# A change to a kernel

A Trainium2 kernel in raw Bass. Each change is traced through the code before it is run; then its result is given, and at the end why.

## The inputs

From the reference program:

~~~python
D_MODEL = 1024
BATCH = 1
SEQ = 512
DEPTH = 1
D_MIX = D_MODEL
ATT_HEADS = 8
ATT_HEAD_DIM = 64
ATT_WIDTH = ATT_HEADS * ATT_HEAD_DIM
DILATED_PATTERNS = ((128, 1), (512, 4), (2048, 16))
Q_BLOCK = 128
ROPE_THETA = 10000.0
GLA_HEADS = 4
GLA_KEY_DIM = 64
GLA_VAL_DIM = 128
GLA_KEY_WIDTH = GLA_HEADS * GLA_KEY_DIM
GLA_VAL_WIDTH = GLA_HEADS * GLA_VAL_DIM
GLA_GATE_RANK = 16
GLA_GATE_NORMALIZER = 16.0
GLA_CHUNK = 64
IN_SPLITS = (ATT_WIDTH, ATT_WIDTH, ATT_WIDTH, GLA_KEY_WIDTH, GLA_KEY_WIDTH,
             GLA_VAL_WIDTH, GLA_VAL_WIDTH, GLA_GATE_RANK)
D_IN = sum(IN_SPLITS)
N_EXPERTS = 32
TOP_K = 4
D_FF = D_MODEL
SWIGLU_LIMIT = 7.0
SWIGLU_ALPHA = 1.702
MOE_BLOCK = 128
NORM_EPS = 1e-6
N_MOD = 6
CHUNK = 64
D_MIX_2 = D_MODEL
D_POOL = D_MIX_2 // 2
POOL_WINDOWS = (2, 4, 8, 16)
N_POOL_GROUPS = len(POOL_WINDOWS)
POOL_GROUP = D_POOL // N_POOL_GROUPS
D_RWKV = D_MIX_2 - D_POOL
RWKV_HEAD = 64
N_RWKV_HEADS = D_RWKV // RWKV_HEAD
DECAY_LORA = 64
def setup_inputs(seed=0):
    out = dict(first_inputs(seed))
    for name, value in second_inputs(seed + 1).items():
        if name != "x":
            out[name + "_2"] = value
    return out
def setup_inputs(seed=0):
    import zlib
    import numpy as np
    out = dict(_drawn_inputs(seed))
    spreads = {}
    factors = {'b_gate_up': 6.79,
     'b_down': 8.0,
     'g_post_ffn': 3.218,
     'pool_scale_2': 3.828,
     'a0_2': 3.377,
     'k_k_2': 7.205,
     'k_a_2': 2.739,
     'gn_gain_2': 3.206,
     'gn_bias_2': 7.855}
    for name, (base, spread) in spreads.items():
        noise = np.random.default_rng([zlib.crc32(name.encode()), seed]).standard_normal(out[name].shape)
        drawn = base * np.exp(spread * noise) if base else spread * noise
        out[name] = __import__('jax').numpy.asarray(drawn.astype(out[name].dtype))
    for name, factor in factors.items():
        out[name] = (out[name] * factor).astype(out[name].dtype)
    return out
~~~

## The kernel

This version passes the check below. Parts that the changes do not touch are left out, as marked.

~~~python
from contextlib import ExitStack
import numpy as np
# ... lines 3 to 8 stand in the diff
ACT = mybir.ActivationFunctionType
AX = mybir.AxisListType
P = 128
S = 512
NT = S // P
D = 1024
KT = D // P
# ... lines 16 to 20 left out
QG, KG, VG, RG, LR = 1536, 1792, 2048, 2560, 3072
NE, TOPK = 32, 4
# ... lines 23 to 28 stand in the diff
LIMIT, ALPHA = 7.0, 1.702
CH = 64
D_IN2 = 3200
NF2 = D_IN2 // P
LOG_DECAY = float(np.exp(-0.5))
# ... lines 34 to 36 left out
IDENT, ONES, BLOCK, CUM, SUF, BEFORE, LT, LE = range(8)
# ... lines 38 to 40 left out
def square_constants():
    i = np.arange(P)[:, None]
    j = np.arange(P)[None, :]
    same = i // CH == j // CH
# ... lines 45 to 59 left out
def attention_constant():
# ... lines 61 to 66 left out
    return np.ascontiguousarray(m.reshape(NT, P, S).transpose(1, 0, 2))
def rope_constant():
    half = DA // 2
    freq = (10000.0 ** (-np.arange(half, dtype=np.float32) / half)).astype(np.float32)
    ang = np.arange(S, dtype=np.float32)[:, None] * freq[None, :]
# ... lines 72 to 84 stand in the diff
    return np.ascontiguousarray(np.broadcast_to(m, (P, 4, 16)))
class Chain:
    def __init__(self, sem):
        self.sem, self.n = sem, 0
    def on(self, eng):
        def chained(ins):
            self.n += 1
            ins.then_inc(self.sem, 1)
            eng.wait_ge(self.sem, self.n)
        return chained
class Core:
    def __init__(self, nc, ctx, dram):
        self.nc, self.ctx, self.d = nc, ctx, dram
        self.sb = lambda n, s, dt=F32, at=None: (at or ctx).enter_context(nc.sbuf_tensor(n, s, dt))
        self.sem = lambda n: ctx.enter_context(nc.semaphore(n))
        self.pp = [ctx.enter_context(nc.psum_tensor(f"banks{j}", [P, 1024], F32)) for j in range(4)]
# ... lines 101 to 108 left out
        def sem(name):
            own.append(self.nc.alloc_semaphore(name))
            return own[-1]
        ctx.callback(give_back)
        return sem
    def bank(self, n):
        return self.pp[n // 2][:, (n % 2) * 512:(n % 2) * 512 + 512]
def flat(ap):
    return ap.rearrange("p a b -> p (a b)")
def stage_front(k, front):
    nc, d = k.nc, k.d
    k.x = k.sb("x", [P, NT, D])
    k.eps = k.sb("eps", [P, 2])
    k.gate2 = k.sb("gate2", [P, D])
    k.sq = k.sb("sq", [P, NSQ_KEPT, P])
# ... lines 124 to 130 stand in the diff
        sb = lambda n, s, dt=F32: k.sb(n, s, dt, at=ctx)
        sem = k.stage_semaphores(ctx)
        hT = sb("hT", [P, KT, S])
        stage = sb("stage", [P, 3, KT, 512])
# ... lines 135 to 164 left out
        with nc.Block() as block:
            @block.sync
            def _(sp):
                sp.dma_start(col[:], d["cols"][:, C0:C0 + KT]).then_inc(small_in, 16)
# ... lines 169 to 308 left out
        sb = lambda n, s, dt=F32: k.sb(n, s, dt, at=ctx)
        sem = k.stage_semaphores(ctx)
        log_count = sb("log_count", [P, NT, S])
        zeros = sb("zero_rows", [P, D])
        table = sb("rope_table", [P, NT, 2, 2, half])
# ... lines 314 to 322 left out
        const_in = sem("attn_const_in")
# ... lines 324 to 453 left out
def linear_attention(k):
# ... lines 455 to 457 left out
    with ExitStack() as ctx:
        sb = lambda n, s, dt=F32: k.sb(n, s, dt, at=ctx)
        sem = k.stage_semaphores(ctx)
# ... lines 461 to 476 left out
        const_in = sem("gla_const_in")
# ... lines 478 to 497 left out
        with nc.Block() as block:
# ... lines 499 to 615 left out
            def _(dve):
# ... lines 617 to 633 left out
                dve.tensor_tensor(kl[:], k.proj[:, :, KG:KG + KW], part(2), ALU.mult).then_inc(qk_ready, 1)
                mask = k.sq[:, LE, :].bitcast(U32).unsqueeze(1).broadcast_to([P, HG // 2, P])
                dve.wait_ge(grow_ready, 4)
                for t in range(NT):
# ... lines 638 to 645 left out
                    for c in range(2):
                        n = 2 * t + c
                        if n + 1 < NCH:
                            for p in range(2):
                                ins = dve.scalar_tensor_tensor(
# ... lines 651 to 654 left out
                            dve.sem_inc(state_ready, 1)
# ... lines 656 to 668 left out
def stage_router(k, front):
    nc, d = k.nc, k.d
    with ExitStack() as ctx:
        sb = lambda n, s, dt=F32: k.sb(n, s, dt, at=ctx)
        sem = k.stage_semaphores(ctx)
        turned = sb("catT", [P, KT, S])
        h2 = sb("h2", [P, NT, D])
        scaled = sb("scaled", [P, D])
        junk = sb("router_junk", [P, D])
        sumsq = sb("router_sumsq", [P, 2, NT])
# ... lines 679 to 685 stand in the diff
        top = sb("top", [P, NT, 8])
        index = sb("index", [P, NT, 8], U32)
        indexf = sb("indexf", [P, NT, 8])
        onehot = sb("onehot", [P, NT, TOPK, NE])
        work = sb("route_work", [P, NT, TOPK, NE])
        chosen = sb("chosen", [P, NT, NE])
# ... lines 692 to 702 stand in the diff
        y_ps = sem("y_ps")
# ... lines 704 to 706 left out
        y_read = sem("y_read")
# ... lines 708 to 719 left out
        dest_ready = sem("dest_ready")
# ... lines 721 to 723 left out
        with nc.Block() as block:
            @block.sync
# ... lines 726 to 735 stand in the diff
                    sp.dma_start(d["h2"][t * P:(t + 1) * P, :], h2[:, t, :]).then_inc(h2_out, 16)
                sp.wait_ge(h2_out, 16 * NT)
            @block.gpsimd
            def _(pool):
                pool.memset(none[:], 0).then_inc(none_set, 1)
                pool.wait_ge(none_out, 16)
                pool.wait_ge(const_in, 64)
                pool.wait_ge(dest_ready, 1)
                for t in range(NT):
# ... lines 745 to 751 stand in the diff
            def _(pe):
                ident = k.sq[:, IDENT, :]
                def turn_and_project(t):
# ... lines 755 to 762 left out
                    if t >= 2:
                        pe.wait_ge(y_read, t - 1)
# ... lines 765 to 770 left out
                    mm.then_inc(y_ps, 1)
# ... lines 772 to 787 left out
                pe.wait_ge(const_in, 64)
# ... lines 789 to 808 left out
            def _(act):
# ... lines 810 to 812 left out
                def evac(bank0, ps, ready, t):
                    for part in range(2):
                        act.wait_ge(ps, 2 * t + part + 1)
                        act.activation(turned[:, 4 * part:4 * part + 4, t * P:(t + 1) * P],
                                       k.bank(bank0 + part).rearrange("p (a b) -> p a b", b=P),
                                       ACT.Copy).then_inc(ready, 1)
                chain = k.act_chain.on(act)
                for t in range(NT + 1):
                    if t < NT:
                        evac(0, cat_ps, catT_ready, t)
                    if t < NT:
                        act.wait_ge(y_ps, t + 1)
# ... lines 825 to 827 left out
                        act.sem_inc(y_sumsq, 1)
# ... lines 829 to 832 left out
                        act.sem_inc(x_sumsq, 1)
# ... lines 834 to 840 left out
            def _(dve):
                chain = k.dve_chain.on(dve)
                for t in range(NT):
# ... lines 844 to 847 left out
                    dve.sem_inc(y_read, 1)
# ... lines 849 to 854 left out
                dve.wait_ge(const_in, 64)
                dve.wait_ge(logits_ps, 1)
                over_t = lambda ap, n=NT: ap.unsqueeze(1).broadcast_to([P, n, NE])
                chain(dve.tensor_tensor(logits[:], k.bank(0)[:, 0:NT * NE].rearrange("p (t e) -> p t e", e=NE),
                                        over_t(b_router[:]), ALU.add))
                for t in range(NT):
                    ins = dve.max(top[:, t, :], logits[:, t, :])
                chain(ins)
                for t in range(NT):
                    ins = dve.max_index(index[:, t, :], top[:, t, :], logits[:, t, :])
# ... lines 865 to 876 stand in the diff
                ins.then_inc(chosen_ready, 1)
                dve.wait_ge(gate_exp, 1)
                chain(dve.tensor_reduce(gsum[:], k.gates[:], AX.X, ALU.add))
# ... lines 880 to 882 left out
                for t in range(NT):
                    ins = dve.tensor_tensor(work[:, t], onehot[:, t],
                                            k.gates[:, t, :].unsqueeze(2).broadcast_to([P, TOPK, NE]), ALU.mult)
                chain(ins)
                for t in range(NT):
                    ins = dve.tensor_reduce(gate_e[:, t, :], work[:, t].rearrange("p c e -> p e c"), AX.X,
                                            ALU.add)
# ... lines 890 to 1090 stand in the diff
        sb = lambda n, s, dt=F32: k.sb(n, s, dt, at=ctx)
        sem = k.stage_semaphores(ctx)
        choice = sb("choice", [P, NT, TOPK, D])
        b_down = sb("b_down", [NE, D])
# ... lines 1095 to 1104 left out
        with nc.Block() as block:
# ... lines 1106 to 1125 left out
            def _(act):
                chain = k.act_chain.on(act)
                for t in range(NT):
                    act.wait_ge(acc_ready, t + 1)
                    chain(act.activation(junk[:], acc[:, t % 2, :], ACT.Square, accum_out=sumsq[:, t:t + 1]))
                    act.activation(rstd[:, t:t + 1], sumsq[:, t:t + 1], ACT.Sqrt, scale=1.0 / D,
                                   bias=k.eps[:, 0:1]).then_inc(acc_sumsq, 1)
# ... lines 1133 to 1165 left out
    k.last = k.sb("last_decay", [P, 4, NCH])
# ... lines 1167 to 1172 left out
        sb = lambda n, s, dt=F32: k.sb(n, s, dt, at=ctx)
        sem = k.stage_semaphores(ctx)
        hT = sb("h3T", [P, KT, S])
# ... lines 1176 to 1313 left out
        sb = lambda n, s, dt=F32: k.sb(n, s, dt, at=ctx)
        sem = k.stage_semaphores(ctx)
# ... lines 1316 to 1435 left out
        sem = k.stage_semaphores(ctx)
# ... lines 1437 to 1457 left out
        sb = lambda n, s, dt=F32: k.sb(n, s, dt, at=ctx)
        sem = k.stage_semaphores(ctx)
# ... lines 1460 to 1607 left out
        sb = lambda n, s, dt=F32: k.sb(n, s, dt, at=ctx)
# ... lines 1609 to 1621 left out
        sb = lambda n, s, dt=F32: k.sb(n, s, dt, at=ctx)
        sem = k.stage_semaphores(ctx)
# ... lines 1624 to 1631 left out
        y_ps = sem("rwkv_y_ps")
        y_read = sem("rwkv_y_read")
# ... lines 1634 to 1710 left out
        sb = lambda n, s, dt=F32: k.sb(n, s, dt, at=ctx)
        sem = k.stage_semaphores(ctx)
# ... lines 1713 to 1837 left out
def kernel(**inputs):
    import concourse.bacc as bacc
    from concourse.bass_utils import run_bass_kernel_spmd
    a = {n: np.asarray(v) for n, v in inputs.items()}
    arrays = {
        "x": a["x"][0],
        "cols": packed_columns(a),
# ... lines 1845 to 1855 stand in the diff
    }
# ... lines 1857 to 1864 left out
    for n, v in arrays.items():
        v = np.ascontiguousarray(v)
        sent["in_" + n] = v
        dram[n] = nc.dram_tensor("in_" + n, v.shape, mybir.dt.from_np(v.dtype), kind="ExternalInput").ap()
    dram["out"] = nc.dram_tensor("out", [S, D], F32, kind="ExternalOutput").ap()
    dram["h2"] = nc.dram_tensor("h2_rows", [S, D], F32, kind="Internal").ap()
    dram["slot_token"] = nc.dram_tensor("slot_token", [(NBLK + 1) * SLOTS, 1], I32, kind="Internal").ap()
    dram["expert_rows"] = nc.dram_tensor("expert_rows", [NBLK * SLOTS, D], F32, kind="Internal").ap()
# ... lines 1873 to 1875 left out
~~~

## The check

Each version is built for the chip and then run in the instruction-level simulator with its race detector on. The run must end, and the outputs must be finite and agree with the reference within bounds. A version can fail by a data race, a semaphore race, a deadlock, NaN or inf, wrong values, a read of memory that it has not written, or a refusal by the build. The simulator fills memory that was never written with NaN and refuses most reads of bytes that still belong to an earlier tile.

## Change 1, to the kernel above

~~~diff
--- before.py
+++ after.py
@@ -3,6 +3,7 @@
 import concourse.bass as bass
 from concourse import mybir
 F32 = mybir.dt.float32
+F32R = mybir.dt.float32r
 I32 = mybir.dt.int32
 U32 = mybir.dt.uint32
 ALU = mybir.AluOpType
@@ -23,6 +24,7 @@
 SLOTS = 128
 EXTRA = (S * TOPK) // (SLOTS + 1)
 NBLK = NE + EXTRA
+TABLE = 3 * (NBLK + 1) + 2
 NM = 8
 GN_EPS = 64e-5
 EPS = 1e-6
@@ -72,13 +74,12 @@
     cs = np.stack([np.cos(ang), np.sin(ang)], 1).astype(np.float32)
     both = np.stack([cs * DA ** -0.5, cs], 1)
     return np.ascontiguousarray(both.reshape(NT, P, 2, 2, half).transpose(1, 0, 2, 3, 4))
-def route_constant():
-    m = np.zeros((5, NE), np.float32)
-    m[0] = np.arange(NE)
-    m[1] = np.arange(NE) * SLOTS
-    m[2] = np.arange(NE)
-    m[3] = (NE - 1) * SLOTS
-    return np.ascontiguousarray(np.broadcast_to(m, (P, 5, NE)))
+def count_constant():
+    return np.ascontiguousarray(np.broadcast_to(np.arange(NBLK + 1, dtype=np.float32), (P, NBLK + 1)))
+def picked_constant():
+    e = np.arange(NE)[:, None]
+    p = np.arange(P)[None, :]
+    return np.ascontiguousarray(((p % NE == e) & (p < 2 * NE)).astype(np.float32).reshape(-1, 1))
 def pool_constant():
     pos = np.arange(16)
     m = np.stack([1.0 / np.minimum(pos + 1, w) for w in WINDOWS]).astype(np.float32)
@@ -124,7 +125,7 @@
     k.dest = k.sb("dest", [P, NT, TOPK], I32)
     k.gates = k.sb("gates", [P, NT, TOPK])
     k.gateT = k.sb("gateT", [NE, S])
-    k.table = k.sb("table", [1, 2 * NE + 1], I32)
+    k.table = k.sb("table", [1, TABLE], I32)
     k.mod = k.sb("mod", [P, 6, D], at=front)
     k.proj = k.sb("proj", [P, NT, D_IN], at=front)
     with ExitStack() as ctx:
@@ -679,7 +680,7 @@
         rstd = sb("router_rstd", [P, 2, NT])
         w_router = sb("w_router", [P, KT, NE])
         b_router = sb("b_router", [P, NE])
-        route = sb("route_const", [P, 5, NE])
+        count = sb("count_const", [P, NBLK + 1])
         token = sb("token", [P, NT], I32)
         none = sb("none", [P, NBLK + 1], I32)
         logits = sb("logits", [P, NT, NE])
@@ -692,11 +693,12 @@
         gate_e = sb("gate_e", [P, NT, NE])
         gsum = sb("gsum", [P, NT])
         rank = sb("rank", [P, NT, NE])
-        over = sb("over", [P, NT, NE])
-        cnt = sb("cnt", [P, 6, NE])
-        cmp = sb("cmp", [P, NE, NE])
-        destf = sb("destf", [P, NT, TOPK])
-        ends = sb("ends", [P, 2 * NE + 1])
+        ones = sb("ones_row", [P, NE])
+        cnt = sb("cnt", [P, 3, NE])
+        cmp = sb("cmp", [P, NBLK + 1, NE])
+        destf = sb("destf", [P, 3, NT, TOPK])
+        listed = sb("listed", [P, NT, TOPK], I32)
+        plan = sb("plan", [P, TABLE])
         const_in = sem("router_const_in")
         cat_ps = sem("cat_ps")
         catT_ready = sem("catT_ready")
@@ -726,10 +728,10 @@
             def _(sp):
                 sp.dma_start(w_router[:], d["router_w"].rearrange("(k p) n -> p k n", p=P)).then_inc(const_in, 16)
                 sp.dma_start(b_router[:], row(d["router_b"][0:1, :])).then_inc(const_in, 16)
-                sp.dma_start(route[:], d["route"]).then_inc(const_in, 16)
+                sp.dma_start(count[:], d["count"]).then_inc(const_in, 16)
                 sp.dma_start(token[:], d["token"]).then_inc(const_in, 16)
                 sp.wait_ge(none_set, 1)
-                sp.dma_start(d["slot_token"].rearrange("(p n) one -> p (n one)", p=P),
+                sp.dma_start(d["slot_token"].rearrange("(p n) one -> p (n one)", p=SLOTS),
                              none[:]).then_inc(none_out, 16)
                 for t in range(NT):
                     sp.wait_ge(h2_ready, t + 1)
@@ -745,7 +747,7 @@
                     for c in range(TOPK):
                         pool.indirect_dma_start(
                             out=d["slot_token"],
-                            out_offset=bass.IndirectOffsetOnAxis(ap=k.dest[:, t, c:c + 1], axis=0),
+                            out_offset=bass.IndirectOffsetOnAxis(ap=listed[:, t, c:c + 1], axis=0),
                             in_=token[:, t:t + 1], in_offset=None).then_inc(lists_out, 16)
                 pool.wait_ge(lists_out, 16 * NT * TOPK)
             @block.tensor
@@ -865,12 +867,12 @@
                 chain(ins)
                 chain(dve.tensor_copy(indexf[:], index[:]))
                 for t in range(NT):
-                    ins = dve.tensor_tensor(onehot[:, t], over_t(route[:, 0, :], TOPK),
+                    ins = dve.tensor_tensor(onehot[:, t], over_t(count[:, 0:NE], TOPK),
                                             indexf[:, t, 0:TOPK].unsqueeze(2).broadcast_to([P, TOPK, NE]),
                                             ALU.is_equal)
                 dve.tensor_tensor(k.gates[:], top[:, :, 0:TOPK], top[:, :, 0:1].broadcast_to([P, NT, TOPK]),
                                   ALU.subtract).then_inc(gate_diff, 1)
-                chain(dve.memset(over[:], 1.0))
+                chain(dve.memset(ones[:], 1.0))
                 for t in range(NT):
                     ins = dve.tensor_reduce(chosen[:, t, :], onehot[:, t].rearrange("p c e -> p e c"), AX.X,
                                             ALU.add)
@@ -890,201 +892,399 @@
                 ins.then_inc(gateT_ready, 1)
                 dve.wait_ge(rank_ps, 1)
                 dve.tensor_copy(rank[:], k.bank(1)[:, 0:NT * NE].rearrange("p (t e) -> p t e", e=NE))
-                chain(dve.tensor_copy(cnt[:, 0, :], k.bank(1)[:, NT * NE:(NT + 1) * NE]))
-                chain(dve.tensor_scalar(cnt[:, 1, :], cnt[:, 0, :], float(SLOTS), None, ALU.is_gt))
+                total = k.bank(1)[:, NT * NE:(NT + 1) * NE]
+                chain(dve.tensor_scalar(cnt[:, 0, :], total, 0.0, None, ALU.is_gt))
+                for j in range(1, -(-S // SLOTS)):
+                    chain(dve.scalar_tensor_tensor(cnt[:, 0, :], total, float(SLOTS * j), cnt[:, 0, :],
+                                                   ALU.is_gt, ALU.add))
+                chain(dve.tensor_tensor_scan(cnt[:, 1, :], ones[:], cnt[:, 0, :], 0.0, ALU.mult, ALU.add))
+                chain(dve.tensor_tensor(cnt[:, 2, :], cnt[:, 1, :], cnt[:, 0, :], ALU.subtract))
+                for part, of_expert in enumerate((lambda t: rank[:, t, :], lambda t: cnt[:, 2, :])):
+                    for t in range(NT):
+                        ins = dve.tensor_tensor(work[:, t], onehot[:, t], over_t(of_expert(t), TOPK), ALU.mult)
+                    chain(ins)
+                    for t in range(NT):
+                        ins = dve.tensor_reduce(destf[:, part, t, :], work[:, t], AX.X, ALU.add)
+                    chain(ins)
+                chain(dve.tensor_scalar(destf[:, 2], destf[:, 0], float(SLOTS), None, ALU.is_ge))
                 for j in range(2, -(-S // SLOTS)):
-                    chain(dve.scalar_tensor_tensor(cnt[:, 1, :], cnt[:, 0, :], float(SLOTS * j), cnt[:, 1, :],
-                                                   ALU.is_gt, ALU.add))
-                chain(dve.tensor_tensor_scan(cnt[:, 2, :], over[:, 0, :], cnt[:, 1, :], 0.0, ALU.mult, ALU.add))
-                chain(dve.tensor_tensor(cnt[:, 3, :], cnt[:, 2, :], cnt[:, 1, :], ALU.subtract))
-                chain(dve.tensor_scalar(cnt[:, 4, :], cnt[:, 3, :], float(SLOTS), float((NE - 1) * SLOTS),
-                                        ALU.mult, ALU.add))
-                chain(dve.tensor_tensor(cnt[:, 4, :], cnt[:, 4, :], route[:, 1, :], ALU.subtract))
-                chain(dve.tensor_scalar(over[:], rank[:], float(SLOTS), None, ALU.is_ge))
-                chain(dve.tensor_tensor(over[:], over[:], over_t(cnt[:, 4, :]), ALU.mult))
-                chain(dve.tensor_tensor(rank[:], rank[:], over_t(route[:, 1, :]), ALU.add))
-                chain(dve.tensor_tensor(rank[:], rank[:], over[:], ALU.add))
-                for t in range(NT):
-                    ins = dve.tensor_tensor(work[:, t], onehot[:, t], over_t(rank[:, t, :], TOPK), ALU.mult)
-                chain(ins)
-                for t in range(NT):
-                    ins = dve.tensor_reduce(destf[:, t, :], work[:, t], AX.X, ALU.add)
-                chain(ins)
-                dve.tensor_copy(k.dest[:], destf[:]).then_inc(dest_ready, 1)
-                chain(dve.tensor_tensor(cmp[:], cnt[:, 2, :].unsqueeze(1).broadcast_to([P, NE, NE]),
-                                        route[:, 2, :].unsqueeze(2).broadcast_to([P, NE, NE]), ALU.is_le))
-                chain(dve.tensor_reduce(ends[:, NE:2 * NE], cmp[:], AX.X, ALU.add))
-                dve.tensor_scalar(ends[:, NE:2 * NE], ends[:, NE:2 * NE], float(NE - 1), None, ALU.min)
-                dve.tensor_copy(ends[:, 0:NE], route[:, 0, :])
-                chain(dve.tensor_scalar(ends[:, 2 * NE:2 * NE + 1], cnt[:, 2, NE - 1:NE], float(NE), None, ALU.add))
-                chain(dve.tensor_copy(k.table[:], ends[0:1, :]))
+                    chain(dve.scalar_tensor_tensor(destf[:, 2], destf[:, 0], float(SLOTS * j), destf[:, 2],
+                                                   ALU.is_ge, ALU.add))
+                chain(dve.scalar_tensor_tensor(destf[:, 0], destf[:, 2], -float(SLOTS), destf[:, 0],
+                                               ALU.mult, ALU.add))
+                chain(dve.tensor_tensor(destf[:, 1], destf[:, 1], destf[:, 2], ALU.add))
+                chain(dve.scalar_tensor_tensor(listed[:], destf[:, 0], float(NBLK + 1), destf[:, 1],
+                                               ALU.mult, ALU.add))
+                dve.sem_inc(dest_ready, 1)
+                dve.scalar_tensor_tensor(k.dest[:], destf[:, 1], float(SLOTS), destf[:, 0], ALU.mult, ALU.add)
+                many = NBLK + 1
+                chain(dve.tensor_tensor(cmp[:], cnt[:, 1, :].unsqueeze(1).broadcast_to([P, many, NE]),
+                                        count[:].unsqueeze(2).broadcast_to([P, many, NE]), ALU.is_le))
+                chain(dve.tensor_reduce(plan[:, 0:many], cmp[:], AX.X, ALU.add))
+                chain(dve.tensor_scalar(plan[:, 0:many], plan[:, 0:many], float(NE - 1), None, ALU.min))
+                dve.memset(plan[:, many:many + 1], 1.0)
+                chain(dve.tensor_tensor(plan[:, many + 1:2 * many], plan[:, 1:many], plan[:, 0:many - 1],
+                                        ALU.not_equal))
+                chain(dve.tensor_scalar(plan[:, 2 * many:3 * many], plan[:, many:2 * many], 0.0, None,
+                                        ALU.is_equal))
+                chain(dve.tensor_scalar(plan[:, TABLE - 1:TABLE], cnt[:, 1, NE - 1:NE], float(NE), None,
+                                        ALU.max))
+                chain(dve.tensor_scalar(plan[:, TABLE - 2:TABLE - 1], plan[:, TABLE - 1:TABLE], -1.0, None,
+                                        ALU.add))
+                chain(dve.tensor_copy(k.table[:], plan[0:1, :]))
 def stage_experts(k):
     nc, d = k.nc, k.d
+    UP = 2 * P
+    HALF = KT // 2 * UP
     with ExitStack() as ctx:
         sb = lambda n, s, dt=F32: k.sb(n, s, dt, at=ctx)
         sem = k.stage_semaphores(ctx)
-        wgu = sb("wgu", [P, NM, KT * 2 * P])
+        wgu = sb("wgu", [P, NM, KT * UP])
         wd = sb("wd", [P, NM, D])
-        bias_new = sb("bias_new", [P, 2 * NM])
-        bias = sb("bias", [P, 2 * NM])
-        lin_one = sb("lin_one", [P, 2 * NM])
+        wgu_hi = sb("wgu_hi", [P, 2, KT * UP], F32R)
+        wgu_lo = sb("wgu_lo", [P, 2, KT * UP], F32R)
+        wd_hi = sb("wd_hi", [P, 2, D], F32R)
+        wd_lo = sb("wd_lo", [P, 2, D], F32R)
+        bias = sb("bias", [P, NM * UP], F32R)
+        picked = sb("picked", [P, 1])
+        pick = sb("pick", [P, P], F32R)
+        slots = sb("slots", [SLOTS, NBLK + 1], I32)
         slot = sb("slot", [P, 1], I32)
         rows = sb("rows", [P, D])
-        rowsT = sb("rowsT", [P, KT, P])
+        rowsT = sb("rowsT", [P, 2, KT, P], F32R)
         glu = sb("glu", [P, 2, P])
         lin = sb("lin", [P, 2, P])
         prod = sb("prod", [P, 2, P])
         sig = sb("sig", [P, 2, P])
-        hidden = sb("hidden", [P, NM, P])
+        hidden = sb("hidden", [P, 2, P])
+        hT = sb("hiddenT", [P, 2, 2, P], F32R)
         y = sb("y_rows", [P, D])
-        slab_in = [sem(f"slab_in{m}") for m in range(NM)]
+        gu_in = [sem(f"gu_in{m}") for m in range(NM)]
+        wd_in = [sem(f"wd_in{m}") for m in range(NM)]
         bias_in = sem("bias_in")
-        bias_taken = sem("bias_taken")
-        lin_one_set = sem("lin_one_set")
-        slot_in = sem("slot_in")
+        bias_high = sem("bias_high")
+        bias_ready = sem("bias_ready")
+        slab_free = sem("slab_free")
+        picked_in = sem("picked_in")
+        pick_ready = sem("pick_ready")
+        slots_in = sem("slots_in")
+        slot_ready = sem("slot_ready")
         slot_seen = sem("slot_seen")
         rows_in = sem("rows_in")
         rows_ps = sem("rows_ps")
+        rowsT_high = sem("rowsT_high")
         rowsT_ready = sem("rowsT_ready")
-        pair_ps = sem("pair_ps")
-        pair_read = sem("pair_read")
+        gu_high = sem("gu_high")
+        gu_ready = sem("gu_ready")
+        wd_high = sem("wd_high")
+        wd_ready = sem("wd_ready")
+        half_up_ps = sem("half_up_ps")
+        up_ps = sem("up_ps")
+        up_read = sem("up_read")
         glu_ready = sem("glu_ready")
         sig_ready = sem("sig_ready")
         prod_ready = sem("prod_ready")
         hidden_ready = sem("hidden_ready")
-        slab_used = sem("slab_used")
-        y_ps = sem("expert_y_ps")
+        hiddenT_ps = sem("hiddenT_ps")
+        hiddenT_high = sem("hiddenT_high")
+        hiddenT_ready = sem("hiddenT_ready")
+        down_ps = sem("down_ps")
         y_read = sem("expert_y_read")
         y_out = sem("expert_y_out")
-        NBANK = 4
+        f = lambda ap: ap.bitcast(F32)
+        raw_bias = wgu[:, NM - 1, :]
+        def blocks_on(eng):
+            return eng.value_load(k.table[0:1, TABLE - 1:TABLE], min_val=NE, max_val=NBLK)
+        def last_on(eng):
+            return eng.value_load(k.table[0:1, TABLE - 2:TABLE - 1], min_val=NE - 1, max_val=NBLK - 1)
+        def after(eng, sem, n):
+            if not isinstance(n, int) or n > 0:
+                eng.wait_ge(sem, n)
+        def begun(g):
+            return not isinstance(g, int) or g >= 0
         with nc.Block() as block:
             @block.sync
             def _(sp):
-                def load(i, e, first):
-                    if not first:
-                        sp.wait_ge(bias_taken, i)
-                    sp.dma_start(bias_new[:], d["b_gate_up"].rearrange("(e p) n -> e p n", p=P)[
-                        bass.ds(e, 1), :, :].rearrange("e p n -> p (e n)")).then_inc(bias_in, 16)
-                    for m in range(NM):
-                        if not first:
-                            sp.wait_ge(slab_used, (i - 1) * NM + m + 1)
-                        r = (e * NM + m) * P
-                        sp.dma_start(wgu[:, m, :], d["w_gate_up"][bass.ds(r, P), :]).then_inc(slab_in[m], 16)
-                        sp.dma_start(wd[:, m, :], d["w_down"][bass.ds(r, P), :]).then_inc(slab_in[m], 16)
-                blocks = sp.value_load(k.table[0:1, 2 * NE:2 * NE + 1], min_val=NE, max_val=NBLK)
-                load(0, 0, True)
-                with sp.Fori(1, blocks) as i:
-                    e = sp.value_load(k.table[0:1, bass.ds(i, 1)], min_val=0, max_val=NE - 1)
+                def load_picked(i, e):
+                    after(sp, pick_ready, i)
+                    sp.dma_start(picked[:], d["picked"][bass.ds(e * P, P), :]).then_inc(picked_in, 16)
+                def slabs(i, load_gu, load_wd, store=False):
+                    for m in range(NM + 1):
+                        if m == NM - 1 and isinstance(i, int) and i == 0:
+                            sp.wait_ge(bias_ready, 2)
+                        if m < NM:
+                            after(sp, gu_ready, 2 * (NM * (i - 1) + m + 1))
+                            sp.sem_inc(slab_free, 1)
+                            after(sp, gu_in[(m - 3) % NM], 16 * (i + (m >= 3)))
+                            load_gu(m)
+                        if m == 4 and store:
+                            store_rows(i - 1)
+                        if m:
+                            after(sp, wd_ready, NM * (i - 1) + m)
+                            load_wd(m - 1)
+                def store_rows(n):
+                    sp.wait_ge(y_read, n)
+                    sp.dma_start(d["expert_rows"][bass.ds(n * SLOTS - SLOTS, SLOTS), :], y[:]).then_inc(y_out, 16)
+                def load(i, e, store=True):
+                    rows_of = lambda m: bass.ds((e * NM + m) * P, P)
+                    slabs(i, lambda m: sp.dma_start(wgu[:, m, :], d["w_gate_up"][rows_of(m), :]
+                                                    ).then_inc(gu_in[m], 16),
+                          lambda m: sp.dma_start(wd[:, m, :], d["w_down"][rows_of(m), :]
+                                                 ).then_inc(wd_in[m], 16), store)
+                def expert(i):
+                    return sp.value_load(k.table[0:1, bass.ds(i, 1)], min_val=0, max_val=NE - 1)
+                sp.dma_start(slots[:], d["slot_token"].rearrange("(p n) one -> p (n one)", p=SLOTS)
+                             ).then_inc(slots_in, 16)
+                for part in range(2):
+                    sp.dma_start(raw_bias[part * NE:(part + 1) * NE, :], d["b_gate_up"]).then_inc(bias_in, 16)
+                blocks = blocks_on(sp)
+                for i in range(2):
+                    e = expert(i)
+                    load_picked(i, e)
                     load(i, e, False)
+                with sp.Fori(2, blocks) as i:
+                    e = expert(i)
+                    other = sp.value_load(k.table[0:1, bass.ds(i + (NBLK + 1), 1)], min_val=0, max_val=1)
+                    same = sp.value_load(k.table[0:1, bass.ds(i + 2 * (NBLK + 1), 1)], min_val=0, max_val=1)
+                    load_picked(i, e)
+                    with sp.If(other > 0):
+                        load(i, e)
+                    with sp.If(same > 0):
+                        slabs(i, lambda m: sp.sem_inc(gu_in[m], 16), lambda m: sp.sem_inc(wd_in[m], 16), True)
+                load_picked(blocks, NE - 1)
+                last = last_on(sp)
+                sp.wait_ge(gu_ready, 2 * NM * last + 2)
+                sp.sem_inc(gu_in[0], 16)
+                store_rows(last)
+                store_rows(last + 1)
             @block.gpsimd
             def _(pool):
-                blocks = pool.value_load(k.table[0:1, 2 * NE:2 * NE + 1], min_val=NE, max_val=NBLK)
-                pool.memset(lin_one[:], 0.0).then_inc(lin_one_set, 1)
-                pool.wait_ge(lin_one_set, 1)
-                pool.memset(lin_one[:, 1::2], 1.0).then_inc(lin_one_set, 1)
-                def fetch(i, first):
-                    pool.dma_start(slot[:], d["slot_token"][bass.ds(i * SLOTS, SLOTS), :]).then_inc(slot_in, 16)
-                    if not first:
-                        pool.wait_ge(rows_ps, 2 * i)
-                    pool.wait_ge(slot_in, 16 * i + 16)
+                blocks = blocks_on(pool)
+                def gather(i):
+                    after(pool, rows_in, 16 * i)
+                    pool.tensor_copy(slot[:], slots[:, bass.ds(i, 1)]).then_inc(slot_ready, 1)
+                    after(pool, rows_ps, 2 * i)
+                    pool.wait_ge(slot_ready, i + 1)
                     pool.sem_inc(slot_seen, 1)
                     pool.indirect_dma_start(
                         out=rows[:], out_offset=None, in_=d["h2"],
                         in_offset=bass.IndirectOffsetOnAxis(ap=slot[:, 0:1], axis=0)).then_inc(rows_in, 16)
-                fetch(0, True)
-                with pool.Fori(1, blocks + 1) as i:
-                    pool.wait_ge(rows_in, 16 * i)
-                    fetch(i, False)
+                def split_wd(g, m):
+                    if begun(g):
+                        pool.wait_ge(wd_high, g + 1)
+                        pool.tensor_tensor(wd_lo[:, m % 2, :], wd[:, m, :], f(wd_hi[:, m % 2, :]),
+                                           ALU.subtract).then_inc(wd_ready, 1)
+                def steps(i):
+                    for m in range(NM):
+                        split_wd(NM * i + m - 1, (m - 1) % NM)
+                        if m == 0:
+                            gather(i + 1)
+                pool.wait_ge(slots_in, 16)
+                gather(0)
+                steps(0)
+                with pool.Fori(1, blocks) as i:
+                    steps(i)
+                split_wd(NM * last_on(pool) + (NM - 1), NM - 1)
                 pool.wait_ge(rows_in, 16 * blocks + 16)
+                pool.wait_ge(picked_in, 16 * blocks + 16)
                 pool.wait_ge(y_out, 16 * blocks + 16)
             @block.tensor
             def _(pe):
-                ident = k.sq[:, IDENT, :]
-                blocks = pe.value_load(k.table[0:1, 2 * NE:2 * NE + 1], min_val=NE, max_val=NBLK)
-                def turn(i):
+                blocks = blocks_on(pe)
+                def turn_rows(i):
                     pe.wait_ge(rows_in, 16 * i + 16)
                     for q in range(KT):
                         mm = pe.transpose(k.bank(6 + q // 4)[:, (q % 4) * P:(q % 4 + 1) * P],
-                                          rows[:, q * P:(q + 1) * P], ident)
+                                          rows[:, q * P:(q + 1) * P], k.sq[:, IDENT, :])
                         if q % 4 == 3:
                             mm.then_inc(rows_ps, 1)
-                def up(i, m):
-                    pe.wait_ge(slab_in[m], 32 * i + 32)
-                    pe.wait_ge(pair_read, NM * i + m + 1)
-                    for part in range(2):
-                        for q in range(KT):
-                            c = (q * 2 + part) * P
-                            mm = pe.matmul(k.bank(m % NBANK)[:, part * P:(part + 1) * P],
-                                           wgu[:, m, c:c + P], rowsT[:, q, :],
-                                           start=(q == 0), stop=(q == KT - 1))
-                    mm.then_inc(pair_ps, 1)
-                def down(i, m):
-                    pe.wait_ge(hidden_ready, NM * i + m + 3)
-                    if m == 0:
-                        pe.wait_ge(y_read, i + 1)
-                    for n in range(2):
-                        mm = pe.matmul(k.bank(4 + n), hidden[:, m, :], wd[:, m, n * 512:(n + 1) * 512],
-                                       start=(m == 0), stop=(m == NM - 1))
-                    mm.then_inc(slab_used, 1)
-                turn(0)
-                with pe.Fori(0, blocks) as i:
-                    pe.wait_ge(rowsT_ready, 2 * i + 2)
+                def up(g, m, i):
+                    after(pe, up_read, g - 1)
+                    out = k.bank(m % 2)[:, 0:UP]
+                    pe.matmul(out, pick[:], bias[:, m * UP:(m + 1) * UP], start=True, stop=False)
+                    for q in range(KT):
+                        if q % (KT // 2) == 0:
+                            pe.wait_ge(gu_ready, 2 * g + 1 + q // (KT // 2))
+                            if m == 0:
+                                pe.wait_ge(rowsT_ready, 2 * i + 1 + q // (KT // 2))
+                        hi, lo = (w[:, m % 2, q * UP:(q + 1) * UP] for w in (wgu_hi, wgu_lo))
+                        pe.matmul(out, rowsT[:, 0, q, :], hi, start=False, stop=False)
+                        pe.matmul(out, rowsT[:, 0, q, :], lo, start=False, stop=False)
+                        mm = pe.matmul(out, rowsT[:, 1, q, :], hi, start=False, stop=(q == KT - 1))
+                        if q == KT // 2 - 1:
+                            mm.then_inc(half_up_ps, 1)
+                    mm.then_inc(up_ps, 1)
+                def turn_hidden(g, m):
+                    if begun(g):
+                        pe.wait_ge(hidden_ready, g + 1)
+                        after(pe, hiddenT_ready, g - 1)
+                        pe.transpose(k.bank(2 + m % 2)[:, 0:P], hidden[:, m % 2, :],
+                                     k.sq[:, IDENT, :]).then_inc(hiddenT_ps, 1)
+                def down(g, m, i):
+                    if begun(g):
+                        pe.wait_ge(hiddenT_ready, g + 1)
+                        pe.wait_ge(wd_ready, g + 1)
+                        if m == 0:
+                            after(pe, y_read, i)
+                        for a, w in ((0, wd_hi), (0, wd_lo), (1, wd_hi)):
+                            for n in range(2):
+                                mm = pe.matmul(k.bank(4 + n), hT[:, m % 2, a, :],
+                                               w[:, m % 2, n * 512:(n + 1) * 512],
+                                               start=(m == 0 and a == 0 and w is wd_hi),
+                                               stop=(m == NM - 1 and a == 1))
+                        mm.then_inc(down_ps, 1)
+                def steps(i):
+                    pe.wait_ge(pick_ready, i + 1)
                     for m in range(NM):
-                        up(i, m)
-                        if m:
-                            down(i, m - 1)
-                    turn(i + 1)
-                    down(i, NM - 1)
+                        g = NM * i + m
+                        if m == NM - 1:
+                            turn_rows(i + 1)
+                        up(g, m, i)
+                        turn_hidden(g - 1, (m - 1) % NM)
+                        down(g - 2, (m - 2) % NM, i)
+                turn_rows(0)
+                pe.wait_ge(bias_ready, 2)
+                steps(0)
+                with pe.Fori(1, blocks) as i:
+                    steps(i)
+                last = NM * last_on(pe)
+                turn_hidden(last + (NM - 1), NM - 1)
+                down(last + (NM - 2), NM - 2, blocks)
+                down(last + (NM - 1), NM - 1, blocks)
             @block.scalar
             def _(act):
-                blocks = act.value_load(k.table[0:1, 2 * NE:2 * NE + 1], min_val=NE, max_val=NBLK)
-                def evac(i):
-                    for part in range(2):
-                        act.wait_ge(rows_ps, 2 * i + part + 1)
-                        act.activation(rowsT[:, 4 * part:4 * part + 4, :],
-                                       k.bank(6 + part).rearrange("p (a b) -> p a b", b=P),
-                                       ACT.Copy).then_inc(rowsT_ready, 1)
-                act.sem_inc(y_read, 1)
-                act.sem_inc(y_out, 16)
-                evac(0)
-                with act.Fori(0, blocks) as i:
-                    for m in range(NM):
-                        act.wait_ge(glu_ready, NM * i + m + 1)
-                        act.wait_ge(hidden_ready, NM * i + m + 1)
+                blocks = blocks_on(act)
+                def sigmoid(g, m):
+                    if begun(g):
+                        act.wait_ge(glu_ready, g + 1)
+                        after(act, hidden_ready, g - 1)
                         act.activation(sig[:, m % 2, :], glu[:, m % 2, :], ACT.Sigmoid,
                                        scale=ALPHA).then_inc(sig_ready, 1)
-                    act.wait_ge(pair_ps, NM * i + NM)
-                    evac(i + 1)
-                    act.wait_ge(slab_used, NM * i + NM)
+                def gu_highs(g, m, i):
+                    act.wait_ge(gu_in[m], 16 * i + 16)
+                    after(act, up_ps, g - 1)
+                    for h in range(2):
+                        act.activation(wgu_hi[:, m % 2, h * HALF:(h + 1) * HALF],
+                                       wgu[:, m, h * HALF:(h + 1) * HALF], ACT.Copy).then_inc(gu_high, 1)
+                def wd_highs(g, m, i):
+                    if begun(g):
+                        act.wait_ge(wd_in[m], 16 * i + 16)
+                        after(act, down_ps, g - 1)
+                        act.activation(wd_hi[:, m % 2, :], wd[:, m, :], ACT.Copy).then_inc(wd_high, 1)
+                def row_highs(i, g=None):
+                    for part in range(2):
+                        if g is not None:
+                            act.wait_ge(up_ps if part else half_up_ps, g + 1)
+                        act.wait_ge(rows_ps, 2 * i + part + 1)
+                        act.activation(rowsT[:, 0, 4 * part:4 * part + 4, :],
+                                       k.bank(6 + part).rearrange("p (a b) -> p a b", b=P),
+                                       ACT.Copy).then_inc(rowsT_high, 1)
+                def hidden_high(g, m):
+                    if begun(g):
+                        act.wait_ge(hiddenT_ps, g + 1)
+                        after(act, down_ps, g - 1)
+                        act.activation(hT[:, m % 2, 0, :], k.bank(2 + m % 2)[:, 0:P],
+                                       ACT.Copy).then_inc(hiddenT_high, 1)
+                def read_y(i):
+                    act.wait_ge(down_ps, NM * i + NM)
                     act.wait_ge(y_out, 16 * i + 16)
                     act.activation(y[:], k.pp[2][:, :], ACT.Copy).then_inc(y_read, 1)
-                    act.wait_ge(y_read, i + 2)
-                    act.dma_start(d["expert_rows"][bass.ds(i * SLOTS, SLOTS), :], y[:]).then_inc(y_out, 16)
+                def steps(i):
+                    for m in range(NM):
+                        g = NM * i + m
+                        before = (m - 1) % NM
+                        sigmoid(g - 1, before)
+                        if m == 2 and begun(i - 1):
+                            read_y(i - 1)
+                        gu_highs(g + 1, (m + 1) % NM, i + (m == NM - 1))
+                        wd_highs(g - 1, before, i - (m == 0))
+                        if m == NM - 1:
+                            row_highs(i + 1, g)
+                        hidden_high(g - 1, before)
+                act.sem_inc(y_out, 16)
+                act.wait_ge(bias_in, 32)
+                act.wait_ge(bias_ready, 1)
+                act.activation(bias[:], raw_bias, ACT.Copy).then_inc(bias_high, 1)
+                gu_highs(0, 0, 0)
+                row_highs(0)
+                steps(0)
+                with act.Fori(1, blocks) as i:
+                    steps(i)
+                last = last_on(act)
+                end = NM * last + (NM - 1)
+                sigmoid(end, NM - 1)
+                wd_highs(end, NM - 1, last)
+                hidden_high(end, NM - 1)
+                read_y(last)
             @block.vector
             def _(dve):
-                blocks = dve.value_load(k.table[0:1, 2 * NE:2 * NE + 1], min_val=NE, max_val=NBLK)
-                dve.sem_inc(pair_read, NBANK)
-                dve.sem_inc(hidden_ready, 2)
-                dve.wait_ge(lin_one_set, 2)
-                with dve.Fori(0, blocks) as i:
-                    dve.wait_ge(bias_in, 16 * i + 16)
-                    dve.tensor_tensor(bias[:], bias_new[:], lin_one[:], ALU.add).then_inc(bias_taken, 1)
-                    dve.wait_ge(bias_taken, i + 1)
+                blocks = blocks_on(dve)
+                def activate(g, m):
+                    if begun(g):
+                        dve.wait_ge(up_ps, g + 1)
+                        dve.tensor_scalar(glu[:, m % 2, :], k.bank(m % 2)[:, 0:P], LIMIT, None,
+                                          ALU.min).then_inc(glu_ready, 1)
+                        dve.tensor_scalar(lin[:, m % 2, :], k.bank(m % 2)[:, P:UP], LIMIT, -LIMIT,
+                                          ALU.min, ALU.max).then_inc(up_read, 1)
+                        dve.wait_ge(glu_ready, g + 1)
+                        dve.wait_ge(up_read, g + 1)
+                        dve.scalar_tensor_tensor(prod[:, m % 2, :], lin[:, m % 2, :], 1.0,
+                                                 glu[:, m % 2, :], ALU.add, ALU.mult).then_inc(prod_ready, 1)
+                def finish_hidden(g, m):
+                    if begun(g):
+                        dve.wait_ge(prod_ready, g + 1)
+                        dve.wait_ge(sig_ready, g + 1)
+                        dve.tensor_tensor(hidden[:, m % 2, :], prod[:, m % 2, :], sig[:, m % 2, :],
+                                          ALU.mult).then_inc(hidden_ready, 1)
+                def gu_lows(g, m, h):
+                    dve.wait_ge(gu_high, 2 * g + h + 1)
+                    part = slice(h * HALF, (h + 1) * HALF)
+                    dve.tensor_tensor(wgu_lo[:, m % 2, part], wgu[:, m, part], f(wgu_hi[:, m % 2, part]),
+                                      ALU.subtract).then_inc(gu_ready, 1)
+                def row_lows(i):
+                    for part in range(2):
+                        dve.wait_ge(rowsT_high, 2 * i + part + 1)
+                        four = slice(4 * part, 4 * part + 4)
+                        dve.tensor_tensor(rowsT[:, 1, four, :], k.bank(6 + part).rearrange(
+                            "p (a b) -> p a b", b=P), f(rowsT[:, 0, four, :]),
+                            ALU.subtract).then_inc(rowsT_ready, 1)
+                def hidden_low(g, m):
+                    if begun(g):
+                        dve.wait_ge(hiddenT_high, g + 1)
+                        dve.tensor_tensor(hT[:, m % 2, 1, :], k.bank(2 + m % 2)[:, 0:P],
+                                          f(hT[:, m % 2, 0, :]), ALU.subtract).then_inc(hiddenT_ready, 1)
+                def pick_expert(i):
+                    dve.wait_ge(picked_in, 16 * i + 16)
+                    dve.tensor_copy(pick[:], picked[:].broadcast_to([P, P])).then_inc(pick_ready, 1)
+                def steps(i):
                     for m in range(NM):
-                        dve.wait_ge(pair_ps, NM * i + m + 1)
-                        dve.tensor_scalar(glu[:, m % 2, :], k.bank(m % NBANK)[:, 0:P],
-                                          bias[:, 2 * m:2 * m + 1], LIMIT, ALU.add, ALU.min).then_inc(glu_ready, 1)
-                        dve.tensor_scalar(lin[:, m % 2, :], k.bank(m % NBANK)[:, P:2 * P],
-                                          bias[:, 2 * m + 1:2 * m + 2], LIMIT + 1.0,
-                                          ALU.add, ALU.min).then_inc(pair_read, 1)
-                        dve.wait_ge(glu_ready, NM * i + m + 1)
-                        dve.wait_ge(pair_read, NM * i + m + 1 + NBANK)
-                        dve.scalar_tensor_tensor(prod[:, m % 2, :], lin[:, m % 2, :], 1.0 - LIMIT,
-                                                 glu[:, m % 2, :], ALU.max, ALU.mult).then_inc(prod_ready, 1)
-                        dve.wait_ge(prod_ready, NM * i + m + 1)
-                        dve.wait_ge(sig_ready, NM * i + m + 1)
-                        dve.tensor_tensor(hidden[:, m, :], prod[:, m % 2, :], sig[:, m % 2, :],
-                                          ALU.mult).then_inc(hidden_ready, 1)
+                        g = NM * i + m
+                        before = (m - 1) % NM
+                        activate(g - 1, before)
+                        finish_hidden(g - 1, before)
+                        gu_lows(g + 1, (m + 1) % NM, 0)
+                        gu_lows(g + 1, (m + 1) % NM, 1)
+                        if m == NM - 1:
+                            row_lows(i + 1)
+                            dve.wait_ge(up_ps, g + 1)
+                            pick_expert(i + 1)
+                        hidden_low(g - 1, before)
+                dve.memset(raw_bias[2 * NE:P, :], 0.0).then_inc(bias_ready, 1)
+                dve.wait_ge(bias_high, 1)
+                low = slice(NE, 2 * NE)
+                dve.tensor_tensor(bias[low, :], raw_bias[low, :], f(bias[low, :]), ALU.subtract
+                                  ).then_inc(bias_ready, 1)
+                gu_lows(0, 0, 0)
+                gu_lows(0, 0, 1)
+                pick_expert(0)
+                row_lows(0)
+                steps(0)
+                with dve.Fori(1, blocks) as i:
+                    steps(i)
+                last = NM * last_on(dve) + (NM - 1)
+                activate(last, NM - 1)
+                finish_hidden(last, NM - 1)
+                hidden_low(last, NM - 1)
 def stage_combine(k):
     nc, d = k.nc, k.d
     with ExitStack() as ctx:
@@ -1845,11 +2045,12 @@
         "w_gate_up": a["w_gate_up"][0].reshape(NE, KT, P, NM, P, 2).transpose(0, 3, 2, 1, 5, 4).reshape(
             NE * NM * P, KT * 2 * P),
         "w_down": a["w_down"][0].reshape(NE * NM * P, D),
-        "b_gate_up": a["b_gate_up"][0].reshape(NE, NM, P, 2).transpose(0, 2, 1, 3).reshape(NE * P, 2 * NM),
+        "b_gate_up": a["b_gate_up"][0].reshape(NE, NM, P, 2).transpose(0, 1, 3, 2).reshape(NE, NM * 2 * P),
+        "picked": picked_constant(),
         "square": square_constants(),
         "log_count": attention_constant(),
         "rope": rope_constant(),
-        "route": route_constant(),
+        "count": count_constant(),
         "pool_inverse": pool_constant(),
         "token": np.ascontiguousarray(np.arange(S, dtype=np.int32).reshape(NT, P).T),
         "w_gate_lr": np.concatenate([a["w_gate_lr"][0], a["b_gate"]]),
~~~

### Trace

1. Diff in order.
 - Header: `F32R`; `TABLE = 3 * (NBLK + 1) + 2`. EXTRA = 2048//129 = 15, NBLK = 47, TABLE = 146.
 - Constants: `route` goes; `count` [128,48] and `picked` [4096,1] come.
 - Front: `k.table` becomes [1,146].
 - Router tiles: `count`, `ones`, `cnt` with 3 rows, `cmp` [P,48,32], `destf` [P,3,4,4], `listed`, `plan`.
 - Router DMAs: `slot_token` is viewed slot-major; the scatter uses `listed`.
 - Router DVE: block-count arithmetic and the table.
 - Experts: rewritten. F32R hi/lo pairs, banks 0-1 up, 2-3 hidden transpose, 4-5 down, 6-7 rows; 46 semaphores; `store_rows` moves to SP; slabs are reused when the expert repeats.
 - Host arrays: `b_gate_up` becomes [32,2048], plus `picked` and `count`.

2. Router arithmetic. `cnt[:,0]` counts total > 0, 128, 256, 384, which is ceil(c/128) up to 4. The scan gives inclusive ends in row 1, and row 2 gives starts. The block total is at most 32 + (2048-32)//128 = 47, which fits. Rank 300: `destf[:,2]` = 2, slot 300-256 = 44, block start+2. `listed` = 44*48 + block; the maximum is 127*48+46 = 6142 of 6144 rows. `k.dest` = block*128 + slot, matching `expert_rows`. Values are exact in fp32.

3. Are router hazards left open? Both `part` rounds end in `chain(ins)`, so `work` is not rewritten under a reader. `listed` is chained before `dve.sem_inc(dest_ready, 1)`, and Pool waits for that and for `none_out`. `k.dest` has no increment of its own, but the Pool scatter now reads `listed`, and `k.dest` is not read in this block's printed lines. DVE is strict FIFO, and a later chained DVE result is awaited. Closed.

4. Table. Columns 0..47 hold experts capped at 31. Column 48 is 1.0; 49..95 hold e[i] != e[i-1]; 96..143 hold the negation; 144 holds blocks-1; 145 holds max(total,32). The `not_equal` reads 1:48 and 0:47, written by the chained min. SP reads i+48 and i+96 with i at most 46. Every column is written before the copy to `k.table`. Unused columns of `slot_token` keep the zero memset, so gathers there fetch row 0, including column `blocks` (at most 47 of 48).

5. Layout in the expert stage. `rowsT[:,0,q,:]` is stationary and `wgu` columns q*256..q*256+255 move, so the output is [slot, part*128+col]. Host bias order (e,m,part,p) gives the same columns. `bias` rows 0-31 are hi and 32-63 lo; 64-127 come from the memset. `picked` selects p%32==e for p<64, so the first matmul adds hi+lo. `start=True` sits only on that bias matmul, and a bank holds one group. glu, lin, (lin+1)*glu*sigmoid reproduce the former formula, whose bias carried the +1. Hidden is transposed, then multiplies `wd` rows. hi*hi+hi*lo+lo*hi drops only lo*lo, so the precision loss is small.

6. `raw_bias` aliases `wgu[:,7,:]`. Could slab 7 overwrite it early? SP waits `bias_ready` 2 before that load. The second increment is DVE's subtraction, which waited for ACT's copy, which waited for `bias_in` 32 and `bias_ready` 1. No cycle: none of these needs slab 7. PE also waits for 2. The partition ranges start at 32 and 64, and both DVE inputs start in the same quadrant.

7. Slab reuse. For i=1, m=0 SP waits `gu_ready` 2*(0+1)=2, both halves split by ACT and DVE. For i=2, m=7: 2*(8+8)=32, g=15. `wd_ready` for load m-1 is 8(i-1)+m, the right count. In the `same` branch 16 is added by hand after the same waits, so `gu_in[m]` is 16(i+1) either way. The throttle for m<3 needs 16i on slab m+5 of block i-1, already issued. After the loop SP adds 16 to `gu_in[0]`, meeting ACT's 16*blocks+16 at the last m=7.

8. Double buffers. `gu_highs(g+1)` waits `up_ps` g, so up(g-1), the last user of that parity, is finished; it also implies DVE's earlier read of `wgu_hi`. `wd_highs(G)` waits `down_ps` G-1, covering down(G-2) and Pool's read before it. `hT` is guarded the same way. `hidden[G%2]` has no direct wait on the transpose of G-2. Is it racing? finish_hidden(G) needs `sig_ready` G+1; ACT issues that sigmoid only after hidden_high(G-1) waited `hiddenT_ps` G. Closed transitively.

9. PSUM collisions. up(g) waits `up_read` g-1, emitted by the later of the two DVE reads. turn_hidden(g) waits `hiddenT_ready` g-1; in banks 2-3 ACT reads first and DVE after `hiddenT_high`. Banks 6-7 are rewritten at m=7 after up at m=0 waited `rowsT_ready` 2i+2. down at m=0 waits `y_read` i. ACT reads bank 7 while DVE may read bank 6: different banks.

10. rowsT. At m=7 ACT writes half 0 after `half_up_ps` g+1 and half 1 after `up_ps` g+1. The half-up increment sits on the third matmul at q=3, and PE matmuls complete in program order, as the Trainium skill states on TensorE's queue. DVE's lows follow the highs. `pick` is rewritten only after `up_ps` g+1.

11. Deadlock, middle block i. PE step g does up(g), turn(g-1), down(g-2). up(g) needs lows from step g-1; turn needs hidden(g-1), made early in step g; down(g-2) needs hidden_low(g-2) and wd split g-2, both from step g-1. ACT's `read_y(i-1)` at m=2 needs down 8i-1, done by PE at m=1, and y_out 16i, the store of block i-2. SP issues that in slabs(i), m=4, whose waits concern block i-1. slabs(i) starts once wd slab 8(i-1)-1 is split, at steps(i-1), m=0; slab 0 of block i is needed at steps(i-1), m=7. `load_picked(i)` needs pick_expert(i-1) from steps(i-2). No backward edge.

12. First and last trips. Steps(0) skips negatives through `begun` and `after`. `gather(1)` waits `rows_ps` 2, given by turn_rows(0). At the end, SP waits `gu_ready` 16*last+2, produced in steps(last-1), then stores last-1 and last. `read_y(last)` needs y_out 16*last+16: the initial 16 plus `last` stores. Pool's final 16*blocks+16 for y, rows and picked all match.

13. Space. Experts: 98304 slabs, 32768 gu pairs, 16384 wd pairs, 8192 bias, 8192 rowsT, 8192 rows and y, and about 7900 small, near 179900 bytes. Printed kept tiles (x 16384, gate2 4096, gateT 2048, table 584, `sq` at most 4096 if eight squares are kept) bring it to about 207200 of about 212800. `NSQ_KEPT` stands in left-out lines, so the total cannot be formed exactly. `front` cannot be open here, since the previous experts with `mod` and `proj` would already pass the limit. The stage's 46 semaphores are below the 256 on the core, of which some are reserved.

14. Operand legality. Every F32R matmul pairs F32R with F32R, written by producers with F32R output; transposes stay F32. Pool touches only SBUF. VectorE has at most one PSUM tensor input each time. PSUM writes come from PE only.

15. Weighing. No fault was followed to a failure. The riskiest new access is DVE rewriting `hidden[:, m % 2, :]` without a direct wait, closed by `act.wait_ge(hiddenT_ps, g + 1)` ahead of the next sigmoid. What remains is the narrow SBUF margin and builder rules for F32R. The forecast is that the check is passed.

Verdict before the run: it passes the check (chance of passing: 82 in 100).

### Result

The version passed the check.

## Why change 1 passed

A near version was refused by the build:

~~~text
negative_wait: it waits on a semaphore against a negative constant, or a register that may be negative, for which a chip waits for ever: leave such a wait out: ['Activation_tmp_4282', 'PE_tmp_3973', 'PE_tmp_3977', 'SP_tmp_3098', 'SP_tmp_3104']
~~~

From that version to this one (the hunks that bear on the fault; 2 others are left out):

~~~diff
--- before.py
+++ after.py
@@ -25,5 +25,5 @@
 EXTRA = (S * TOPK) // (SLOTS + 1)
 NBLK = NE + EXTRA
-TABLE = 3 * (NBLK + 1) + 1
+TABLE = 3 * (NBLK + 1) + 2
 NM = 8
 GN_EPS = 64e-5
@@ -930,4 +930,6 @@
                 chain(dve.tensor_scalar(plan[:, TABLE - 1:TABLE], cnt[:, 1, NE - 1:NE], float(NE), None,
                                         ALU.max))
+                chain(dve.tensor_scalar(plan[:, TABLE - 2:TABLE - 1], plan[:, TABLE - 1:TABLE], -1.0, None,
+                                        ALU.add))
                 chain(dve.tensor_copy(k.table[:], plan[0:1, :]))
 def stage_experts(k):
@@ -994,4 +996,6 @@
         def blocks_on(eng):
             return eng.value_load(k.table[0:1, TABLE - 1:TABLE], min_val=NE, max_val=NBLK)
+        def last_on(eng):
+            return eng.value_load(k.table[0:1, TABLE - 2:TABLE - 1], min_val=NE - 1, max_val=NBLK - 1)
         def after(eng, sem, n):
             if not isinstance(n, int) or n > 0:
@@ -1015,11 +1019,11 @@
                             load_gu(m)
                         if m == 4 and store:
-                            store_rows(i - 2)
+                            store_rows(i - 1)
                         if m:
                             after(sp, wd_ready, NM * (i - 1) + m)
                             load_wd(m - 1)
-                def store_rows(i):
-                    sp.wait_ge(y_read, i + 1)
-                    sp.dma_start(d["expert_rows"][bass.ds(i * SLOTS, SLOTS), :], y[:]).then_inc(y_out, 16)
+                def store_rows(n):
+                    sp.wait_ge(y_read, n)
+                    sp.dma_start(d["expert_rows"][bass.ds(n * SLOTS - SLOTS, SLOTS), :], y[:]).then_inc(y_out, 16)
                 def load(i, e, store=True):
                     rows_of = lambda m: bass.ds((e * NM + m) * P, P)
@@ -1049,8 +1053,9 @@
                         slabs(i, lambda m: sp.sem_inc(gu_in[m], 16), lambda m: sp.sem_inc(wd_in[m], 16), True)
                 load_picked(blocks, NE - 1)
-                sp.wait_ge(gu_ready, 2 * (NM * (blocks - 1) + 1))
+                last = last_on(sp)
+                sp.wait_ge(gu_ready, 2 * NM * last + 2)
                 sp.sem_inc(gu_in[0], 16)
-                store_rows(blocks - 2)
-                store_rows(blocks - 1)
+                store_rows(last)
+                store_rows(last + 1)
             @block.gpsimd
             def _(pool):
@@ -1143,8 +1148,8 @@
                 with pe.Fori(1, blocks) as i:
                     steps(i)
-                last = NM * blocks
-                turn_hidden(last - 1, NM - 1)
-                down(last - 2, NM - 2, blocks)
-                down(last - 1, NM - 1, blocks)
+                last = NM * last_on(pe)
+                turn_hidden(last + (NM - 1), NM - 1)
+                down(last + (NM - 2), NM - 2, blocks)
+                down(last + (NM - 1), NM - 1, blocks)
             @block.scalar
             def _(act):
@@ -1206,9 +1211,10 @@
                 with act.Fori(1, blocks) as i:
                     steps(i)
-                last = NM * blocks - 1
-                sigmoid(last, NM - 1)
-                wd_highs(last, NM - 1, blocks - 1)
-                hidden_high(last, NM - 1)
-                read_y(blocks - 1)
+                last = last_on(act)
+                end = NM * last + (NM - 1)
+                sigmoid(end, NM - 1)
+                wd_highs(end, NM - 1, last)
+                hidden_high(end, NM - 1)
+                read_y(last)
             @block.vector
             def _(dve):
~~~

The easiest place to break was the tail, where the last block's wait counts come from a runtime register. The rule is the message's: a wait against a register that may be negative is refused, because a chip waits for ever on it.

The near version built such counts by subtracting from `blocks`, or in the loop from `i`: `turn_hidden(last - 1, NM - 1)` and `down(last - 2, ...)` on PE, `last = NM * blocks - 1` and `read_y(blocks - 1)` on ACT, and `store_rows(i - 2)`, `store_rows(blocks - 2)` and `2 * (NM * (blocks - 1) + 1)` on SP. The message lists temporaries of these three engines but not which waits; that they are among these is likely. With `blocks` at least 32 and `i` at least 2, the true values were positive, so a hang on a chip from these lines is not shown (not run).

The passing version stores blocks-1 in column `TABLE - 2` and loads it with `min_val=NE - 1`. The tail's own expressions then only add: `NM * last + (NM - 1)`, `2 * NM * last + 2`, `store_rows(last + 1)`; helpers still subtract, as in `after(pe, hiddenT_ready, g - 1)`. In the loop, `store_rows(i - 1)` waits for `n` itself. At `i` = 2 that is 1, the same value as before.

Subtraction alone is not refused: `after(sp, wd_ready, NM * (i - 1) + m)` stands in both versions. Constant waits at or below zero are left out by `after` and `begun`.

The trace in hindsight. The forecast was right. Steps 7, 11 and 12 decided it: they show that the counts are met on middle and last trips. No step asked whether the build could prove a register wait non-negative, which is what the near version failed on; step 12 covers only "Steps(0) skips negatives". Step 11 is false in "whose waits concern block i-1": at m=4 SP also waits for `gu_in[1]` at 16*(i+1), a load of block i already issued, so no cycle follows. Step 13 rested on left-out lines for `NSQ_KEPT`; the build's acceptance settles the space and F32R doubts. The race-free run supports steps 8 to 10 in the simulator.

To carry over. When wait counts in a kernel with a runtime trip count are derived from a register, check the sign of each count at its declared minimum and how the expression subtracts; a count that is positive in fact was still refused here.
